# A change to a kernel

A Trainium2 kernel in raw Bass. Each change is traced through the code before it is run; then its result is given, and at the end why.

## The inputs

From the reference program:

~~~python
D_MODEL = 2048
BATCH = 1
SEQ = 256
DEPTH = 1
GLA_HEADS = 4
GLA_DK = 256
GLA_DV = 512
GLA_GATE_RANK = 16
GLA_GATE_TEMP = 16.0
GLA_CHUNK = 64
DSA_HEADS = 16
DSA_HEAD_DIM = 128
IDX_HEADS = 16
IDX_DIM = 64
DSA_TOPK = 256
DSA_QBLOCK = 128
MEM_LEN = 256
XATTN_HEADS = 4
XATTN_HEAD_DIM = D_MODEL // XATTN_HEADS
PEER_HEADS = 8
PEER_NKEYS = 128
PEER_NEXPERTS = PEER_NKEYS * PEER_NKEYS
PEER_KEY_DIM = 256
PEER_HALF = PEER_KEY_DIM // 2
PEER_TOPK = 16
PEER_BLOCK = 64
ROPE_THETA = 10000.0
RMS_EPS = 1e-6
IN_WIDTHS = (
    GLA_HEADS * GLA_DK,
    GLA_HEADS * GLA_DK,
    GLA_HEADS * GLA_DV,
    GLA_HEADS * GLA_DV,
    GLA_GATE_RANK,
    DSA_HEADS * DSA_HEAD_DIM,
    DSA_HEAD_DIM,
    DSA_HEAD_DIM,
    IDX_HEADS * IDX_DIM,
    IDX_DIM,
    IDX_HEADS,
    D_MODEL,
    D_MODEL,
)
IN_DIM = sum(IN_WIDTHS)
kernel_name = "hybrid_gla_dsa_peer_block"
_drawn_inputs = setup_inputs
def setup_inputs(seed: int = 0) -> dict:
    key = jax.random.key(seed)
    ks = jax.random.split(key, 24)
    f32 = jnp.float32
    D = D_MODEL
    L = DEPTH
    def nrm(k, shape, scale):
        return jax.random.normal(k, shape, f32) * scale
    def gain(k, shape):
        return 1.0 + 0.02 * jax.random.normal(k, shape, f32)
    return {
        "x": nrm(ks[0], (BATCH, SEQ, D), 1.0),
        "mem": nrm(ks[1], (BATCH, MEM_LEN, D), 1.0),
        "positions": jnp.broadcast_to(jnp.arange(SEQ, dtype=jnp.int32), (BATCH, SEQ)),
        "norm_mix_g": gain(ks[2], (L, D)),
        "w_in": nrm(ks[3], (L, D, IN_DIM), D ** -0.5),
        "gla_gate_w2": nrm(ks[4], (L, GLA_GATE_RANK, GLA_HEADS * GLA_DK), GLA_GATE_RANK ** -0.5),
        "gla_gate_b": nrm(ks[5], (L, GLA_HEADS * GLA_DK), 0.1),
        "gla_head_norm_g": gain(ks[6], (L, GLA_HEADS, GLA_DV)),
        "w_proj_gla": nrm(ks[7], (L, GLA_HEADS * GLA_DV, D), (GLA_HEADS * GLA_DV) ** -0.5),
        "w_proj_dsa": nrm(ks[8], (L, DSA_HEADS * DSA_HEAD_DIM, D), (DSA_HEADS * DSA_HEAD_DIM) ** -0.5),
        "w_out": nrm(ks[9], (L, D, D), D ** -0.5),
        "norm_x_g": gain(ks[10], (L, D)),
        "norm_mem_g": gain(ks[11], (L, D)),
        "w_xq": nrm(ks[12], (L, D, XATTN_HEADS * XATTN_HEAD_DIM), D ** -0.5),
        "w_xk": nrm(ks[13], (L, D, XATTN_HEADS * XATTN_HEAD_DIM), D ** -0.5),
        "w_xv": nrm(ks[14], (L, D, XATTN_HEADS * XATTN_HEAD_DIM), D ** -0.5),
        "w_xo": nrm(ks[15], (L, XATTN_HEADS * XATTN_HEAD_DIM, D), (XATTN_HEADS * XATTN_HEAD_DIM) ** -0.5),
        "norm_ffn_g": gain(ks[16], (L, D)),
        "peer_wq": nrm(ks[17], (L, D, PEER_HEADS * PEER_KEY_DIM), D ** -0.5),
        "peer_sub_keys": nrm(ks[18], (L, PEER_HEADS, 2, PEER_NKEYS, PEER_HALF), PEER_HALF ** -0.5),
        "peer_u": nrm(ks[19], (L, PEER_NEXPERTS, D), D ** -0.5),
        "peer_v": nrm(ks[20], (L, PEER_NEXPERTS, D), 0.5),
        "norm_final_g": gain(ks[21], (D,)),
    }
def setup_inputs(seed=0):
    import zlib
    import numpy as np
    out = dict(_drawn_inputs(seed))
    spreads = {}
    factors = {'gla_head_norm_g': 2.787,
     'norm_x_g': 4.819,
     'norm_mem_g': 3.886,
     'norm_final_g': 7.622,
     'norm_ffn_g': 5.867}
    for name, (base, spread) in spreads.items():
        noise = np.random.default_rng([zlib.crc32(name.encode()), seed]).standard_normal(out[name].shape)
        drawn = base * np.exp(spread * noise) if base else spread * noise
        out[name] = jnp.asarray(drawn.astype(out[name].dtype))
    for name, factor in factors.items():
        out[name] = (out[name] * factor).astype(out[name].dtype)
    return out
~~~

## The kernel

This version passes the check below. Parts that the changes do not touch are left out, as marked.

~~~python
from contextlib import ExitStack, contextmanager
import numpy as np
import concourse.bass as bass
from concourse import mybir
F32 = mybir.dt.float32
F32R = mybir.dt.float32r
I32 = mybir.dt.int32
U32 = mybir.dt.uint32
ALU = mybir.AluOpType
ACT = mybir.ActivationFunctionType
AX = mybir.AxisListType
P = 128
T = 256
TT = T // P
D = 2048
# ... lines 16 to 25 left out
PEER_H, NKEYS, PTOP = 8, 128, 16
GROUPS = TT * PEER_H
RING = 8
BATCH = 4
VCOLS = D // 2
LATE = (GROUPS - 2, GROUPS - 1)
EARLY = LATE[0]
LATE_UNIT = 32
# ... lines 34 to 72 left out
def constants():
# ... lines 74 to 76 left out
    for n, m in enumerate(LEVELS):
# ... lines 78 to 88 left out
        self.eng, self.sem, self.apart, self.base, self.n = eng, sem, apart, 0, 0
# ... lines 90 to 115 left out
def hybrid_block(nc, a):
    ctx = ExitStack()
    sems = {}
    def sem(name):
        if name not in sems:
            sems[name] = ctx.enter_context(nc.semaphore(name))
        return sems[name]
    base = (nc.sbuf_base + 63) // 64 * 64
    K = 1024
    def sb(name, shape, at, dt=F32):
        return nc.alloc_sbuf_tensor_at("b_" + name, [P] + list(shape), dt, offset=base + int(at))[:]
    RAW, HI, LO, ACTV, ATTN, HT, SCR, MRG, WRK, SML = (0, 32 * K, 48 * K, 64 * K, 96 * K, 128 * K, 144 * K, 160 * K,
# ... lines 128 to 134 left out
    att_lo = sb("att_lo", [KT, T], ATTN + 16 * K, F32R)
    hT = sb("hT", [KT, T], HT)
    scr = sb("scr", [KT, T], SCR)
    merged = sb("merged", [KT, T], MRG)
    xN = sb("xN", [TT, D], MRG)
    kcT = sb("kcT", [KT, T], MRG)
    vcN = sb("vcN", [TT, D], WRK)
    memN = sb("memN", [TT, D], SCR)
    memT = sb("memT", [KT, T], WRK)
    SMALLW = 3 * P + IDX_H + RANK
    ROWS = DH + IDX_H + RANK
    small_w = sb("small_w", [KT, SMALLW], ATTN)
    cos_d, sin_d, cos_i, sin_i = (sb(n, [T], WRK + k * K) for k, n in enumerate(("cos_d", "sin_d", "cos_i", "sin_i")))
    kiT = sb("kiT", [T], WRK + 4 * K)
    kdT = sb("kdT", [T], WRK + 5 * K)
    vdN = sb("vdN", [TT, DH], WRK + 6 * K)
    score = sb("score", [3 * P], WRK + 7 * K)
    sel_work = sb("sel_work", [3 * P], WRK + 8.5 * K)
    keep = sb("keep", [3 * P], WRK + 10 * K)
    relu = sb("relu", [2, 3 * P], WRK + 11.5 * K)
    idx_w = sb("idx_w", [TT, IDX_H], WRK + 14.5 * K)
    top8 = sb("top8", [8], WRK + 14.75 * K)
    pos_i = sb("pos_i", [T], WRK + 7 * K, I32)
    pos_f = sb("pos_f", [T], WRK + 8 * K)
    angle = sb("angle", [T], WRK + 9 * K)
    turns = sb("turns", [T], WRK + 10 * K)
    qbuf = sb("qbuf", [2, 2, T], SCR)
    swap = sb("swap", [2, T], SCR + 4 * K)
    rot = sb("rot", [2, T], SCR + 6 * K)
    probs = sb("probs", [4, 3, P], SCR + 8 * K)
    cum = sb("cum", [2 * GLA_H, T], WRK)
    attn = sb("attn", [3, P], WRK + 8 * K)
    decay = [sb(f"decay{n}", [2, T], WRK + (9.5 + 2 * n) * K) for n in range(2)]
    osq = sb("osq", [4, T], WRK + 9.5 * K)
    gz = sb("gz", [8, T], SCR)
    ge = sb("ge", [8, T], SCR + 8 * K)
    qg = sb("qg", [2, T], SCR)
    kg = sb("kg", [2, T], SCR + 2 * K)
    onorm = sb("onorm", [4, T], SCR)
    vg = sb("vg", [TT, DV], SCR + 4 * K)
    swish = sb("swish", [4, T], SCR + 8 * K)
    zlev = [sb("zlev0", [2, T], SCR + 12 * K), sb("zlev1", [2, T], SCR + 14 * K), sb("zlev2", [2, T], WRK + 13.5 * K)]
    qx = sb("qx", [2, 4, T], SCR)
    px = sb("px", [2, TT, T], SCR + 8 * K)
    pxT = sb("pxT", [2, TT, T], SCR + 12 * K)
    hN = sb("hN", [TT, D], WRK)
    xnN = sb("xnN", [TT, D], HT)
    skN = sb("skN", [2 * PEER_H, P], MRG)
    skT = sb("skT", [2 * PEER_H, P], MRG + 8 * K)
    qp = sb("qp", [2, 2, T], MRG)
    sims = sb("sims", [GROUPS, 2, NKEYS], SCR)
    R = MRG + 4 * K
    sc = sb("sc", [2, NKEYS], R)
    sc2 = sb("sc2", [2, NKEYS], R + K)
    cand = sb("cand", [PTOP, PTOP], R + 2 * K)
    cand2 = sb("cand2", [PTOP, PTOP], R + 3 * K)
    u_ring = sb("u_ring", [RING, D], ACTV)
    u_first = sb("u_first", [RING // 2, D], RAW)
    spread = sb("spread", [TT, NKEYS, P], RAW)
    late_row = [sb(f"late_row{n}", [D], RAW + n * 64 * K) for n in range(2)]
    late_sum = sb("late_sum", [D], RAW + 8 * K)
    row_hot = sb("row_hot", [RING, NKEYS], MRG)
    col_hot = sb("col_hot", [SPREAD, NKEYS], MRG + 8 * K)
    e_hi = sb("e_hi", [2, BATCH, T], MRG, F32R)
# ... lines 199 to 205 stand in the diff
    ones = sb("ones", [T], s1)
    gains = sb("gains", [G_ROWS], s1 + K)
    g_low = sb("g_low", [T], s1 + K + 384)
    rstd = sb("rstd", [T], s1 + 2 * K + 384)
    masked = sb("masked", [TT, P], s1 + 3 * K + 384)
    sg = sb("sg", [2, 2, T], s1 + 4 * K + 384)
    low_rows = sb("low_rows", [TT, RANK], s1 + 5 * K + 384)
    gain_rows = sb("gain_rows", [P], s1 + 4 * K + 384)
    w2 = sb("w2", [GLA_H * DK], WRK + 11.5 * K)
    isel_all = sb("isel_all", [2, GROUPS * PTOP], s1 + 4 * K + 384)
    w_all = sb("w_all", [GROUPS * PTOP], s1 + 6 * K + 384)
    turned = sb("turned", [3, T], SML + 4 * C_MASK)
    onehot = sb("onehot", [PTOP, PTOP], s1)
    idx_all = sb("idx_all", [GROUPS * PTOP], s1 + K + 384, U32)
    gates_all = sb("gates_all", [GROUPS * PTOP], s1 + 2 * K + 384)
    s0 = s1 + 3 * K + 384
    tv = sb("tv", [2, PTOP], s0)
    ti = sb("ti", [2, PTOP], s0 + 128, U32)
    tif = sb("tif", [2, PTOP], s0 + 256)
    cv = sb("cv", [PTOP], s0 + 384)
    ci = sb("ci", [PTOP], s0 + 448, U32)
    cpart = sb("cpart", [2, PTOP], s0 + 512, U32)
    cpartf = sb("cpartf", [2, PTOP], s0 + 640)
    s2 = s1 + 8 * K + 384
    negmax = sb("negmax", [8], s2)
    psums = sb("psums", [8], s2 + 32)
    prec = sb("prec", [8], s2 + 64)
    gsum = sb("gsum", [8], s2 + 96)
    stat = sb("stat", [8], s2 + 128)
    egate = sb("egate", [PTOP], s2 + 160)
    dots = sb("dots", [PTOP], s2 + 224)
    gelu = sb("gelu", [PTOP], s2 + 288)
    stage_place = sb("stage_place", [3, SPREAD], s2 + 672)
    late_dots = sb("late_dots", [4], s2 + 864)
    stage_idx = sb("stage_idx", [4, PTOP], s2 + 416, U32)
    assert base + s2 + 880 <= nc.sbuf_usable_end
    ident = consts[:, C_IDENT:C_IDENT + P]
    def const(n):
        return consts[:, n:n + 1]
    def mask(n):
        return consts[:, C_MASK + n * P:C_MASK + (n + 1) * P]
    bank = [nc.alloc_psum_tensor(f"bank{n}", [P, 512], F32)[:] for n in range(8)]
    proj = [bank[c].rearrange("p (n t) -> p n t", n=2) for c in range(2)]
    w_landed = [sem(f"w_landed{s}") for s in range(2 * UQ)]
    w_high = sem("w_high")
    w_split = sem("w_split")
    units_used = sem("units_used")
    bank_free = [sem(f"bank_free{c}") for c in range(2)]
    def unit(p, c, q=0):
        return 8 * p + 4 * c + q
    def halves(x, m):
        return x.rearrange("p a (n s m) -> p (a n) s m", s=2, m=m)
    def load_pair(sp, apart, p, sources):
        for c, (w, col) in enumerate(sources):
            rows = w.rearrange("(q k p) n -> q p k n", q=UQ, p=P)
            for q in range(UQ):
                apart(w_split, unit(p, c, q) - 2 * UQ + 1)
                sp.dma_start(raw[:, UQ * c + q], rows[q][:, :, bass.ds(col, CH)]).then_inc(w_landed[UQ * c + q], 16)
    def split_high(act, p, c):
        for q in range(UQ):
            act.wait_ge(w_landed[UQ * c + q], p * 16 + 16)
            wait(act, units_used, unit(p, c, q) - UQ + 1)
            act.activation(w_hi[:, q], raw[:, UQ * c + q], ACT.Copy).then_inc(w_high, 1)
    def split_low(dve, p, c):
        for q in range(UQ):
            dve.wait_ge(w_high, unit(p, c, q) + 1)
            dve.tensor_tensor(w_lo[:, q], raw[:, UQ * c + q], w_hi[:, q].bitcast(F32), ALU.subtract).then_inc(w_split, 1)
    def multiply(pe, p, c, hi, lo, tokens_out=False, operand=None):
        wait(pe, bank_free[c], p)
        for q in range(UQ):
            pe.wait_ge(w_split, unit(p, c, q) + 1)
            if operand is not None:
                operand_ready(pe, operand, q + 1)
            for n in range(2):
                for k in range(UK):
                    kt = UK * q + k
                    for t, (x, w) in enumerate(((hi, w_hi), (lo, w_hi), (hi, w_lo))):
# ... lines 283 to 286 left out
                        mm = pe.matmul(proj[c][:, n], lhs, rhs, start=(q == 0 and n == 0 and k == 0 and t == 0),
                                       stop=(q == UQ - 1 and k == UK - 1 and t == 2), skip_group_check=True)
# ... lines 289 to 291 left out
    def evacuating(eng, split, p, evac, last=False):
        split(eng, p, 1)
        evac(p, 0)
        if not last:
# ... lines 296 to 343 left out
    def operand_low(eng, tag, src, hi, lo, pool=False, quarters=range(4)):
        for q in quarters:
            if (q in LOW_BY_POOL[tag]) == pool:
                eng.wait_ge(sem("operand_high"), nth(OPERANDS, tag, 4) + q + 1)
                s = slice(4 * q, 4 * q + 4)
                eng.tensor_tensor(lo[:, s], src[:, s], hi[:, s].bitcast(F32), ALU.subtract
# ... lines 350 to 357 left out
        before = nth(TURNED, tag, 8)
# ... lines 359 to 366 left out
        before = nth(TURNED, tag, 8)
# ... lines 368 to 371 left out
    def row_tile(k, first=False):
# ... lines 373 to 389 left out
    def _(sp):
# ... lines 391 to 401 left out
        def stream(first, lo, hi, w, col=0):
# ... lines 403 to 415 left out
        for first, name in ((XK, "w_xk"), (WO, "w_out"), (XV, "w_xv"), (XQ, "w_xq"), (XO, "w_xo"), (PQ, "peer_wq")):
            stream(first, 0, 4, square(name))
        sp.wait_ge(sem("dotted"), PEER_H * PTOP)
        sp.wait_ge(sem("seeded"), 1)
        v_rows = a["peer_v"][0]
        def load_values(b, first=False):
            for n in range(4 * BATCH):
                if not (first and n < 4):
                    apart(sem("v_split"), b * 4 * BATCH + (n - 3))
                rows = v_rows[bass.ds(b * 2 * BATCH * P + n // 2 * P, P)]
                sp.dma_start(v_raw[n % 4], rows[:, n % 2 * VCOLS:(n % 2 + 1) * VCOLS]).then_inc(v_landed[n % 4], 16)
        load_values(0, first=True)
        with sp.Fori(1, NKEYS // (2 * BATCH)) as b:
            load_values(b)
        sp.wait_ge(sem("v_split"), 2 * NKEYS - 2)
# ... lines 431 to 438 left out
    def _(pool):
        apart = Apart(pool, sem("keep_ready"))
        def drop_hidden(out, in_, fill, done):
            pool.affine_select(out=out[:, 0:P], in_=in_[:, 0:P], compare_op=ALU.is_ge, fill=fill, base=0,
                               pattern=[[-1, P]], channel_multiplier=1)
            pool.affine_select(out=out[:, P:3 * P], in_=in_[:, P:3 * P], compare_op=ALU.is_ge, fill=fill, base=P,
                               pattern=[[-1, T]], channel_multiplier=1).then_inc(done, 1)
# ... lines 446 to 463 left out
        def gather_rows(g, slot, early=False, chunk=None):
# ... lines 465 to 469 left out
            for k in range(PTOP):
# ... lines 471 to 481 left out
                if chunk is not None and k % 4 == 3:
# ... lines 483 to 486 left out
        def mark_places(c, before, count=SPREAD, part=None):
# ... lines 488 to 494 left out
            for k in range(count) if part is None else range(4 * part, 4 * part + 4):
# ... lines 496 to 520 left out
        for n, g in enumerate(LATE):
# ... lines 522 to 526 left out
        def split_weights(b, slot):
            if b > 1:
                apart(sem("v_used"), (b - 1) * 2 * BATCH)
            w = spread[:, :, b * BATCH:(b + 1) * BATCH].rearrange("p a i t -> p i a t")
            hi, lo = (x[:, slot].rearrange("p i (a t) -> p i a t", a=TT) for x in (e_hi, e_lo))
            pool.tensor_copy(hi, w).then_inc(sem("e_high"), 1)
            apart(sem("e_high"), b)
            pool.tensor_tensor(lo, w, hi.bitcast(F32), ALU.subtract).then_inc(sem("e_split"), 1)
        pool.wait_ge(sem("spread_copied"), T // 4)
        first = LATE_UNIT // (2 * BATCH)
# ... lines 537 to 553 left out
        for b in range(first + 25, NKEYS // BATCH):
            split_weights(b, b % 2)
    @block.scalar
    def _(act):
# ... lines 558 to 574 left out
        for n, tab in enumerate((sin_d, cos_d, sin_i, cos_i)):
            act.wait_ge(sem("angles"), n + 1)
            act.activation(tab, tab, ACT.Sin).then_inc(sem("tables"), 1)
        def swap_halves(src, w, done):
# ... lines 579 to 581 left out
            ins.then_inc(done, 1)
# ... lines 583 to 597 left out
        def dsa_exp(j, par):
            for hh in range(2):
                n = 2 * par + hh
                act.wait_ge(sem("dsa_max"), j * 2 + hh + 1)
                for t, (lo, hi) in enumerate(((0, 1), (1, 3))):
# ... lines 603 to 644 left out
        def gate_step(first, gate_evac=sigmoid_gate):
# ... lines 646 to 773 left out
                    cross_copy_turned(h - 1)
            evacuating(act, split_high, XQ + h, evac)
        cross_exp(XH - 1)
        cross_high(XH - 2)
        cross_copy_turned(XH - 1)
        cross_high(XH - 1)
        run(XO, 0, 4, nothing)
        act.wait_ge(bank_free[1], PQ)
        squares(act, "h3", hT, (0, 2))
        for j in range(8):
            act.wait_ge(sem("rows_turned"), j + 1)
            act.activation(hN[:, j // 4, (j % 4) * 512:(j % 4 + 1) * 512], bank[2 + j % 4], ACT.Copy).then_inc(sem("h_rows"), 1)
        norm_root(act, "h3")
        operand_high(act, "h3", scr, att_hi)
        for n in range(4):
            act.wait_ge(sem("keys_turned"), n + 1)
            act.activation(skT[:, 4 * n:4 * n + 4], bank[2 + n].rearrange("p (g n) -> p g n", g=4), ACT.Copy
                           ).then_inc(sem("keys_ready"), 1)
        split_high(act, PQ, 1)
        operand_ready(act, "h3")
        for t in range(TT):
            act.wait_ge(sem("h_rows"), 8)
            act.activation(scr.rearrange("p k t -> p (k t)")[:, t * D:(t + 1) * D], hN[:, t], ACT.Square,
                           accum_out=gsum[:, t:t + 1]).then_inc(sem("row_squares"), 1)
        act.wait_ge(sem("row_squares"), 2)
        act.activation(stat[:, 0:2], gsum[:, 0:2], ACT.Sqrt, scale=1.0 / D, bias=const(EPSC)).then_inc(sem("row_root"), 1)
        def peer_pair(p, i, last=False):
            def evac(p, c):
                multiplied(act, p, c)
                wait(act, sem("peer_scored"), i * 2 - 2 + c + 1)
                act.activation(qp[:, c], proj[c], ACT.Copy).then_inc(bank_free[c], 1)
            if i > 0:
                split_high(act, p, 1)
            evac(p, 0)
            if not last:
                split_high(act, p + 1, 0)
            evac(p, 1)
            for c in range(2):
                act.wait_ge(sem("peer_scored"), i * 2 + c + 1)
                view = bank[2 + c].rearrange("p (s t n) -> p s t n", s=2, t=TT)
                for t in range(TT):
                    dst = sims[:, bass.ds(i * 2 + (t * PEER_H + c), 1)].rearrange("p g s n -> p (g s) n")
                    ins = act.activation(dst, view[:, :, t], ACT.Copy)
                ins.then_inc(sem("sims_ready"), 1)
        act.wait_ge(sem("keys_ready"), 4)
        def gate_exp(g):
            act.wait_ge(sem("cands_ready"), g + 1)
            act.activation(egate, cv, ACT.Exp, bias=stat[:, 4:5], accum_out=stat[:, 5:6]).then_inc(sem("gate_exped"), 1)
        def spread_out(c, t):
            for m in range(SPREAD // 4):
                act.wait_ge(sem("token_spread"), c * SPREAD + 4 * m + 4)
                act.activation(spread[:, t, :, bass.ds(c * SPREAD + (4 * m - t * P), 4)].rearrange("p i t -> p t i"),
                               bank[m % 2].rearrange("p (t i) -> p t i", t=4),
                               ACT.Copy).then_inc(sem("spread_copied"), 1)
        def turned_tables(t):
            act.wait_ge(sem("tables_in_bank"), t + 1)
            act.activation(turned[:, :, t * P:(t + 1) * P], bank[0][:, 0:3 * P].rearrange("p (n t) -> p n t", n=3), ACT.Copy
                           ).then_inc(sem("tables_turned"), 1)
        def expert_gelu(g):
            act.wait_ge(sem("dotted"), g * PTOP + PTOP)
            wait(act, sem("weights_ready"), g)
            act.activation(gelu, dots, ACT.Gelu_apprx_tanh).then_inc(sem("gelu_ready"), 1)
        def values_high(at, steps, first=False):
            for n in steps:
# ... lines 838 to 843 stand in the diff
        gate_exp(0)
        peer_pair(PQ + 2, 2)
        gate_exp(1)
        peer_pair(PQ + 3, 3, last=True)
        expert_gelu(0)
        gate_exp(2)
        gate_exp(3)
        with act.Fori(1, 8) as g:
            expert_gelu(g)
            gate_exp(g + 3)
        turned_tables(0)
        with act.Fori(8, EARLY - 1) as g:
            expert_gelu(g)
            gate_exp(g + 3)
            spread_out(g - 8, 0)
        expert_gelu(EARLY - 1)
        spread_out(EARLY - 1 - 8, 0)
        for c in range(ALONE, PEER_H):
            spread_out(c, 0)
        turned_tables(1)
        with act.Fori(8, GROUPS - 1) as c:
            spread_out(c, 1)
        values_high(0, range(2), first=True)
        spread_out(GROUPS - 1, 1)
        act.wait_ge(sem("spread_copied"), T // 4)
        act.activation(e_hi[:, 0].rearrange("p i (a t) -> p i a t", a=TT),
                       spread[:, :, 0:BATCH].rearrange("p a i t -> p i a t"), ACT.Copy).then_inc(sem("first_high"), 1)
        values_high(0, range(2, 16), first=True)
        values_high(4, range(16))
        for phase in range(4):
            with act.Fori(0, 4) as i:
                values_high(i * 3 + (LATE_UNIT // 4 + 12 * phase), range(12))
            if phase % 2 == 0:
                act.wait_ge(sem("late_dots"), 2 * phase + 4)
                act.activation(gelu, dots, ACT.Gelu_apprx_tanh).then_inc(sem("gelu_ready"), 1)
        with act.Fori(14, 16) as b:
            values_high(b * 4, range(16))
        for n in (0, 1, 4, 5, 2, 3, 6):
            act.wait_ge(sem("v_used"), 2 * NKEYS - 1 + n % 4 // 2)
            ins = act.activation(hN[:, n // 4, n % 4 * 512:(n % 4 + 1) * 512], bank[n], ACT.Square, accum_out=gsum[:, n:n + 1])
        ins.then_inc(sem("out_squares"), 1)
        act.wait_ge(sem("out_summed"), 1)
        act.activation(stat[:, 6:8], stat[:, 6:8], ACT.Sqrt, scale=1.0 / D, bias=const(EPSC)).then_inc(sem("out_root"), 1)
    @block.tensor
    def _(pe):
        pe.wait_ge(sem("consts_landed"), 16)
        for half in range(2):
            pe.wait_ge(sem(f"x_landed{half}"), 16)
            turn_in(pe, "x", xN, range(4 * half, 4 * half + 4))
        pe.wait_ge(sem("gains_landed"), 16 * 7)
        pe.transpose(bank[7][:, 0:G_ROWS], gain_rows[0:G_ROWS], ident[0:G_ROWS, 0:G_ROWS]).then_inc(sem("gains_turned"), 1)
        pe.wait_ge(sem("ones_ready"), 1)
        norm_sum(pe, "x")
        pe.wait_ge(sem("small_landed"), 16 * 6)
        pe.wait_ge(sem("copied_in"), 8)
        pe.wait_ge(sem("gains_ready"), 1)
        def small(out, lhs, rhs):
            for k in range(KT):
                normed(pe, "x", k // 4 + 1)
                mm = pe.matmul(out, lhs(k), rhs(k), start=(k == 0), stop=(k == KT - 1))
            return mm
        small(bank[2][:, 0:T], lambda k: small_w[:, k, 0:P], lambda k: scr[:, k]).then_inc(sem("small_done"), 1)
        small(bank[3][:, 0:T], lambda k: small_w[:, k, P:2 * P], lambda k: scr[:, k]).then_inc(sem("small_done"), 1)
# ... lines 907 to 941 left out
        def dsa_values(j, par):
            for hh in range(2):
# ... lines 944 to 946 left out
                pe.matmul(b[:, 0:T], vdN[:, 0], probs[:, n, 0:2], start=True, stop=False, skip_group_check=True)
                pe.matmul(b[:, P:T], vdN[:, 1], probs[:, n, 2], start=False, stop=True, skip_group_check=True
# ... lines 949 to 988 left out
        def gla_head(h):
# ... lines 990 to 1015 left out
            for e in range(4):
                b, o = bank[6 + e // 2], (e % 2) * T
                pe.matmul(b[:, o:o + T], vg[:, 0, e * P:(e + 1) * P], attn[:, 0:2], start=True, stop=False,
                          skip_group_check=True)
                mm = pe.matmul(b[:, o + P:o + T], vg[:, 1, e * P:(e + 1) * P], attn[:, 2], start=False, stop=True,
                               skip_group_check=True)
# ... lines 1022 to 1044 left out
        def run(first, lo, hi, hi_op, lo_op, tokens_out=False):
# ... lines 1046 to 1099 left out
        def turn_rows(steps):
            for j in steps:
                if j >= 4:
                    pe.wait_ge(sem("h_rows"), j - 3)
                t = j // 4
                for k in range(4):
                    mm = pe.transpose(bank[2 + j % 4][:, k * P:(k + 1) * P], hT[:, (j % 4) * 4 + k, t * P:(t + 1) * P], ident)
                mm.then_inc(sem("rows_turned"), 1)
        turn_rows(range(8))
        norm_sum(pe, "h3")
        for g in range(2 * PEER_H):
            if g % 4 == 0:
                pe.wait_ge(sem("h_rows"), 5 + g // 4)
            mm = pe.transpose(bank[2 + g // 4][:, (g % 4) * P:(g % 4 + 1) * P], skN[:, g], ident)
            if g % 4 == 3:
                mm.then_inc(sem("keys_turned"), 1)
        def peer_pair(i):
            for c in range(2):
                multiply(pe, i + PQ, c, att_hi, att_lo, operand="h3" if isinstance(i, int) else None)
            if isinstance(i, int):
                pe.wait_ge(sem("keys_ready"), 4)
            for c in range(2):
                pe.wait_ge(bank_free[c], i + PQ + 1)
                wait(pe, sem("sims_ready"), i * 2 + c - 1)
                for s in range(2):
                    for t in range(TT):
                        o = (s * TT + t) * NKEYS
                        mm = pe.matmul(bank[2 + c][:, o:o + NKEYS], qp[:, c, s, t * P:(t + 1) * P],
                                       skT[:, bass.ds(i * 4 + 2 * c + s, 1)].rearrange("p g n -> p (g n)"), start=True, stop=True)
                mm.then_inc(sem("peer_scored"), 1)
        peer_pair(0)
        with pe.Fori(1, 4) as i:
            peer_pair(i)
        def turn_tables(t):
            pe.wait_ge(sem("weights_ready"), min((t + 1) * PEER_H, EARLY))
            wait(pe, sem("spread_copied"), t * P // 4)
            for n, src in enumerate((isel_all[:, 0], isel_all[:, 1], w_all)):
                mm = pe.transpose(bank[0][:, n * P:(n + 1) * P], src[:, t * P:(t + 1) * P], ident)
            mm.then_inc(sem("tables_in_bank"), 1)
            pe.wait_ge(sem("tables_turned"), t + 1)
        def spread_weights(c, first=False, shared=False):
            for k in range(SPREAD):
                if k % 4 == 0 and not (first and k < 8):
                    pe.wait_ge(sem("spread_copied"), c * (SPREAD // 4) + (k // 4 - 1))
                if not shared:
                    pe.wait_ge(sem("places_marked"), c * SPREAD + k + 1)
                elif k < PLACES:
                    pe.wait_ge(sem("places_marked"), c * PLACES + (ALONE * (SPREAD - PLACES) + k + 1))
                elif k % 4 == 0:
                    pe.wait_ge(sem("more_places"), c * ((SPREAD - PLACES) // 4) + ((k - PLACES) // 4 + 1 - ALONE * (SPREAD - PLACES) // 4))
                if shared:
                    pe.wait_ge(sem("rows_ready"), c * SPREAD + (k + 1 - ALONE * SPREAD))
                else:
                    pe.wait_ge(sem("rows_marked"), c * SPREAD + k + 1)
                pe.matmul(bank[k // 4 % 2][:, k % 4 * P:(k % 4 + 1) * P], col_hot[:, k], row_hot[:, k % RING], start=True,
                          stop=True).then_inc(sem("token_spread"), 1)
        def seed(banks):
            for n in banks:
                mm = pe.matmul(bank[n], ident, hN[:, n // 4, n % 4 * 512:(n % 4 + 1) * 512], start=True, stop=False,
                               skip_group_check=True)
            return mm
        def values(b, first=False, last=False):
            for n in range(4 * BATCH):
                if first and n == 0:
# ... lines 1164 to 1178 stand in the diff
        turn_tables(0)
        spread_weights(0, first=True)
        with pe.Fori(1, ALONE) as c:
            spread_weights(c)
        with pe.Fori(ALONE, PEER_H) as c:
            spread_weights(c, shared=True)
        turn_tables(1)
# ... lines 1186 to 1192 stand in the diff
        pe.wait_ge(sem("late_used"), 4 * PTOP)
        for n in range(4):
            pe.matmul(bank[4 + n], ident, late_sum[:, n * 512:(n + 1) * 512], start=False, stop=False, skip_group_check=True)
        values(NKEYS // (2 * BATCH) - 1, last=True)
    @block.vector
    def _(dve):
        link = Chain(dve, sem("vector_step"), Apart(dve, sem("ones_ready")))
        dve.memset(ones, 1.0).then_inc(sem("ones_ready"), 1)
        dve.wait_ge(sem("copied_in"), 8)
        squares(dve, "x", hT, (1, 3), on_activation=False)
        sum_tiles(dve, "x")
        dve.wait_ge(sem("gains_ready"), 1)
        norm_scale(dve, link, "x", hT, G_MIX)
        operand_low(dve, "x", scr, act_hi, act_lo)
        split_low(dve, 0, 0)
        dve.wait_ge(sem("gains_landed"), 16 * 7)
        link(dve.tensor_copy(pos_f, pos_i))
        for inv, sin_t, cos_t in ((INV_D, sin_d, cos_d), (INV_I, sin_i, cos_i)):
            link(dve.tensor_scalar(angle, pos_f, const(inv), None, ALU.mult))
            for tab, shift in ((sin_t, 0.0), (cos_t, 0.25)):
                link(dve.tensor_scalar(turns, angle, 1.0 / (2 * np.pi), shift, ALU.mult, ALU.add))
                link(dve.tensor_scalar(turns, turns, ROUND, None, ALU.add))
                link(dve.tensor_scalar(turns, turns, ROUND, None, ALU.subtract))
                link(dve.scalar_tensor_tensor(out=tab, in0=turns, scalar=-TWO_PI_1, in1=angle, op0=ALU.mult, op1=ALU.add))
                link(dve.scalar_tensor_tensor(out=tab, in0=turns, scalar=-TWO_PI_2, in1=tab, op0=ALU.mult, op1=ALU.add))
                link(dve.scalar_tensor_tensor(out=tab, in0=turns, scalar=-TWO_PI_3, in1=tab, op0=ALU.mult, op1=ALU.add))
                link(dve.tensor_scalar(tab, tab, shift * 2 * np.pi, PI, ALU.add, ALU.min))
                dve.tensor_scalar(tab, tab, -PI, None, ALU.max).then_inc(sem("angles"), 1)
        dve.wait_ge(sem("tables"), 4)
        for tab, sgn in ((sin_d, SGN_D), (sin_i, SGN_I)):
            link(dve.tensor_scalar(tab, tab, const(sgn), None, ALU.mult))
        def rope(src, n, cos_t, sin_t, out, done, bank_done=None):
            wide = [P, n, T]
            ins = dve.tensor_tensor(rot[:, 0:n], src, cos_t.unsqueeze(1).broadcast_to(wide), ALU.mult)
            if bank_done is not None:
                ins.then_inc(bank_done, 1)
            link(dve.tensor_tensor(swap[:, 0:n], swap[:, 0:n], sin_t.unsqueeze(1).broadcast_to(wide), ALU.mult))
            dve.tensor_tensor(out, rot[:, 0:n], swap[:, 0:n], ALU.add).then_inc(done, 1)
        dve.wait_ge(sem("small_swapped"), 1)
        rope(bank[2][:, 0:T].unsqueeze(1), 1, cos_i, sin_i, kiT.unsqueeze(1), sem("small_roped"))
        dve.wait_ge(sem("small_swapped"), 2)
        rope(bank[3][:, 0:T].unsqueeze(1), 1, cos_d, sin_d, kdT.unsqueeze(1), sem("small_roped"))
        def index_add(s):
            if s == 0:
                dve.wait_ge(sem("small_copied"), 1)
            for h in range(4 * s, 4 * s + 4):
                dve.wait_ge(sem("idx_relued"), h + 1)
                wait(dve, sem("idx_added"), h)
                for t, (lo, hi) in enumerate(((0, P), (P, 3 * P))):
                    w = idx_w[:, t, h:h + 1]
                    if h == 0:
                        ins = dve.tensor_scalar(score[:, lo:hi], relu[:, 0, lo:hi], w, None, ALU.mult)
                    else:
                        ins = dve.scalar_tensor_tensor(out=score[:, lo:hi], in0=relu[:, h % 2, lo:hi], scalar=w,
                                                       in1=score[:, lo:hi], op0=ALU.mult, op1=ALU.add)
                ins.then_inc(sem("idx_added"), 1)
        def select():
            dve.wait_ge(sem("hidden_dropped"), 1)
            for lo, hi in ((0, P), (P, 3 * P)):
                if lo == P:
                    split_low(dve, DQ + 1, 0)
                for _ in range(TOPK // 8):
                    link(dve.max(top8, sel_work[:, lo:hi]))
                    link(dve.match_replace(sel_work[:, lo:hi], top8, sel_work[:, lo:hi], TAKEN))
            dve.tensor_scalar(score, sel_work, 2 * HIDDEN, None, ALU.is_le).then_inc(sem("selected"), 1)
        def dsa_softmax(j, par):
            if isinstance(j, int) and j == 0:
                dve.wait_ge(sem("keep_ready"), 1)
                link(dve.tensor_scalar(keep, keep, 1.0, -NEG, ALU.subtract, ALU.mult))
            for hh in range(2):
# ... lines 1263 to 1266 left out
                for t, (lo, hi) in enumerate(((0, 1), (1, 3))):
# ... lines 1268 to 1272 left out
            for hh in range(2):
# ... lines 1274 to 1276 left out
                for t, (lo, hi) in enumerate(((0, 1), (1, 3))):
# ... lines 1278 to 1280 left out
        def dsa_low(j):
            for hh in range(2):
                dve.wait_ge(sem("dsa_high"), j * 2 + hh + 1)
                o = bass.ds(j * 2 + hh, 1)
                dve.tensor_tensor(att_lo[:, o], bank[6 + hh][:, 0:T].unsqueeze(1), att_hi[:, o].bitcast(F32), ALU.subtract
# ... lines 1286 to 1333 left out
        link(dve.scalar_tensor_tensor(out=gz.rearrange(flat), in0=gz.rearrange(flat), scalar=0.0, in1=ge.rearrange(flat),
                                      op0=ALU.min, op1=ALU.subtract))
# ... lines 1336 to 1343 left out
        def gla_head(h):
            def level_diff(lev):
# ... lines 1346 to 1348 left out
                dve.tensor_tensor(decay[lev % 2].rearrange(blocks, m=2 * m), c, c[:, :, m - 1:m].broadcast_to([P, T // m, 2 * m]),
                                  ALU.subtract).then_inc(sem("gla_diff"), 1)
# ... lines 1351 to 1405 left out
            dve.tensor_tensor(att_lo[:, o], onorm, att_hi[:, o].bitcast(F32), ALU.subtract).then_inc(sem("gla_operand"), 1)
# ... lines 1407 to 1431 left out
        def run(first, lo, hi, evac=None):
# ... lines 1433 to 1461 left out
        def cross_low(h):
            dve.wait_ge(sem("cross_high"), h + 1)
            for n in range(2):
                o = slice(4 * h + 2 * n, 4 * h + 2 * n + 2)
                ins = dve.tensor_tensor(act_lo[:, o], bank[6 + n].rearrange("p (e t) -> p e t", e=2), act_hi[:, o].bitcast(F32),
                                        ALU.subtract)
# ... lines 1468 to 1488 left out
        operand_low(dve, "h3", scr, att_hi, att_lo, quarters=(2, 3))
        def norm_rows(t):
            if t == 0:
                dve.wait_ge(sem("row_root"), 1)
                link(dve.reciprocal(stat[:, 2:4], stat[:, 0:2]))
                dve.wait_ge(sem("ffn_gain_landed"), 16 * TT)
            link(dve.scalar_tensor_tensor(out=xnN[:, t], in0=hN[:, t], scalar=stat[:, 2 + t:3 + t], in1=xnN[:, t], op0=ALU.mult,
                                          op1=ALU.mult))
        def top16(*rows):
            link(*[dve.max(v[:, 0:8], src) for v, i, src, rest in rows])
            link(*[dve.max_index(i[:, 0:8], v[:, 0:8], src) for v, i, src, rest in rows],
                 *[dve.match_replace(rest, v[:, 0:8], src, TAKEN) for v, i, src, rest in rows])
            link(*[dve.max(v[:, 8:16], rest) for v, i, src, rest in rows])
            link(*[dve.max_index(i[:, 8:16], v[:, 8:16], rest) for v, i, src, rest in rows])
        wide = [P, PTOP, PTOP]
        iota = consts[:, C_IOTA:C_IOTA + PTOP].unsqueeze(1).broadcast_to(wide)
        def route(g):
            at = bass.ds(g * PTOP, PTOP)
            link(dve.tensor_copy(sc, sims[:, bass.ds(g, 1)].rearrange("p g s n -> p (g s) n")))
            top16(*[(tv[:, s], ti[:, s], sc[:, s], sc2[:, s]) for s in range(2)])
            wait(dve, sem("gate_exped"), g)
            link(dve.tensor_copy(tif, ti),
                 dve.tensor_tensor(cand, tv[:, 0].unsqueeze(2).broadcast_to(wide), tv[:, 1].unsqueeze(1).broadcast_to(wide),
                                   ALU.add))
            top16((cv, ci, cand.rearrange("p a b -> p (a b)"), cand2.rearrange("p a b -> p (a b)")))
            dve.tensor_scalar(stat[:, 4:5], cv[:, 0:1], -1.0, None, ALU.mult).then_inc(sem("cands_ready"), 1)
            link(dve.tensor_scalar(cpart[:, 0], ci, 4, None, ALU.logical_shift_right),
                 dve.tensor_scalar(cpart[:, 1], ci, PTOP - 1, None, ALU.bitwise_and))
            link(dve.tensor_copy(cpartf, cpart))
            hot = (onehot, cand2)
            link(*[dve.tensor_tensor(hot[s], cpartf[:, s].unsqueeze(2).broadcast_to(wide), iota, ALU.is_equal)
                   for s in range(2)])
            link(*[dve.tensor_tensor(hot[s], hot[s], tif[:, s].unsqueeze(1).broadcast_to(wide), ALU.mult) for s in range(2)])
            link(*[dve.tensor_reduce(isel_all[:, s, at], hot[s], AX.X, ALU.add) for s in range(2)])
            dve.scalar_tensor_tensor(out=idx_all[:, at], in0=isel_all[:, 0, at], scalar=float(NKEYS), in1=isel_all[:, 1, at],
                                     op0=ALU.mult, op1=ALU.add).then_inc(sem("routed"), 1)
            dve.wait_ge(sem("gate_exped"), g + 1)
            link(dve.reciprocal(stat[:, 5:6], stat[:, 5:6]))
            link(dve.tensor_scalar(gates_all[:, at], egate, stat[:, 5:6], None, ALU.mult))
        def dot_rows(g, t):
            for k in range(PTOP):
                dve.wait_ge(u_landed[k % RING], g * 32 + (k // RING + 1) * 16)
                u = row_tile(k, first=isinstance(g, int) and g == 0)
                dve.tensor_tensor_reduce(u, u, xnN[:, t], 1.0, 0.0, ALU.mult, ALU.add, dots[:, k:k + 1]
                                         ).then_inc(sem("dotted"), 1)
        def weigh(g):
            at = bass.ds(g * PTOP, PTOP)
            dve.wait_ge(sem("gelu_ready"), g + 1)
            dve.tensor_tensor(w_all[:, at], gelu, gates_all[:, at], ALU.mult).then_inc(sem("weights_ready"), 1)
        def mark_rows(c):
            if isinstance(c, int):
                dve.wait_ge(sem("tables_turned"), c // PEER_H + 1)
            for k in range(SPREAD):
                if k == PLACES:
                    dve.wait_ge(sem("token_spread"), c * SPREAD)
                    for j in range(PLACES, SPREAD, 4):
                        dve.tensor_tensor(col_hot[:, j:j + 4], consts[:, C_IOTA:].unsqueeze(1).broadcast_to([P, 4, NKEYS]),
                                          turned[:, 1, bass.ds(c * SPREAD + j, 4)].unsqueeze(2).broadcast_to([P, 4, NKEYS]),
                                          ALU.is_equal).then_inc(sem("more_places"), 1)
                dve.wait_ge(sem("token_spread"), c * SPREAD + (k + 1 - RING))
                token = bass.ds(c * SPREAD + k, 1)
                dve.tensor_scalar(row_hot[:, k % RING], consts[:, C_IOTA:], turned[:, 0, token], turned[:, 2, token],
                                  ALU.is_equal, ALU.mult).then_inc(sem("rows_ready"), 1)
# ... lines 1552 to 1560 stand in the diff
                for k in range(4):
                    at = i * 3 + (LATE_UNIT // 4 + 12 * phase)
                    values_low(at, (3 * k,))
                    dve.wait_ge(sem(f"late_landed{k % 2}"), i * 32 + (phase * 128 + k // 2 * 16 + 16))
                    row = late_row[k % 2]
                    if phase % 2 == 0:
                        dve.tensor_tensor_reduce(row, row, xnN[:, 1], 1.0, 0.0, ALU.mult, ALU.add, late_dots[:, k:k + 1]
                                                 ).then_inc(sem("late_used"), 1)
                    else:
                        dve.wait_ge(sem("late_used"), i * 4 + (phase * PTOP + k))
                        dve.scalar_tensor_tensor(out=late_sum, in0=row, scalar=w_all[:, bass.ds(i * 4 + (g * PTOP + k), 1)],
                                                 in1=late_sum, op0=ALU.mult, op1=ALU.add).then_inc(sem("late_used"), 1)
                    values_low(at, (3 * k + 1, 3 * k + 2))
                    if phase % 2 == 0 and k == 3:
                        dve.wait_ge(sem("late_used"), i * 4 + (phase * PTOP + 4))
                        dve.tensor_copy(dots[:, bass.ds(i * 4, 4)], late_dots).then_inc(sem("late_dots"), 1)
                        dve.wait_ge(sem("late_dots"), i + (2 * phase + 1))
        run(PQ, 0, 1, nothing)
        norm_rows(0)
        run(PQ, 1, 2, nothing)
        dve.wait_ge(sem("sims_ready"), 1)
        route(0)
        split_low(dve, PQ + 2, 1)
        norm_rows(1)
        split_low(dve, PQ + 3, 0)
        dve.wait_ge(sem("sims_ready"), 2)
        route(1)
        evacuating(dve, split_low, PQ + 3, nothing, last=True)
        dot_rows(0, 0)
        link(dve.memset(w_all[:, EARLY * PTOP:], 0.0))
        dve.wait_ge(sem("sims_ready"), PEER_H)
        route(2)
        weigh(0)
        route(3)
        with link.loop(1, 8, ROUTE_PER) as g:
            dot_rows(g, 0)
            route(g + 3)
            weigh(g)
        with link.loop(8, EARLY - 1, ROUTE_PER) as g:
            dot_rows(g, 1)
            route(g + 3)
            weigh(g)
        dot_rows(EARLY - 1, 1)
        weigh(EARLY - 1)
        for c in range(ALONE, PEER_H + 1):
            mark_rows(c)
        with dve.Fori(9, GROUPS) as c:
            mark_rows(c)
        values_low(0, range(2), first=True)
        dve.wait_ge(sem("first_high"), 1)
        hi, lo = (x[:, 0].rearrange("p i (a t) -> p i a t", a=TT) for x in (e_hi, e_lo))
        dve.tensor_tensor(lo, spread[:, :, 0:BATCH].rearrange("p a i t -> p i a t"), hi.bitcast(F32), ALU.subtract
                          ).then_inc(sem("first_split"), 1)
        values_low(0, range(2, 16), first=True)
        values_low(4, range(16))
        for n, g in enumerate(LATE):
            late_rows(g, 2 * n)
            if n == 0:
                dve.wait_ge(sem("e_split"), 7)
                link(dve.memset(late_sum, 0.0))
            weigh(g)
            dve.wait_ge(sem("weights_ready"), g + 1)
            late_rows(g, 2 * n + 1)
        with dve.Fori(14, 16) as b:
            values_low(b * 4, range(16))
        dve.wait_ge(sem("v_used"), 2 * NKEYS)
# ... lines 1627 to 1657 left out
~~~

## The check

Each version is built for the chip and then run in the instruction-level simulator with its race detector on. The run must end, and the outputs must be finite and agree with the reference within bounds. A version can fail by a data race, a semaphore race, a deadlock, NaN or inf, wrong values, a read of memory that it has not written, or a refusal by the build. The simulator fills memory that was never written with NaN and refuses most reads of bytes that still belong to an earlier tile.

## Change 1, to the kernel above

~~~diff
--- before.py
+++ after.py
@@ -199,7 +199,7 @@
     e_lo = sb("e_lo", [2, BATCH, T], MRG + 8 * K, F32R)
     v_raw = [sb(f"v_raw{n}", [VCOLS], (HT if n < 2 else WRK + 4 * K) + n % 2 * 4 * K + n // 2 * 4 * K) for n in range(4)]
     v_hi = sb("v_hi", [2, VCOLS], SCR, F32R)
-    v_lo = sb("v_lo", [2, VCOLS], SCR + 8 * K, F32R)
+    v_lo = [sb(f"v_lo{n}", [VCOLS], at, F32R) for n, at in enumerate((SCR + 8 * K, SCR + 12 * K, WRK, WRK + 4 * K))]
     gfin = sb("gfin", [D], HT)
     consts = sb("consts", [C_END], SML)
     s1 = SML + 4 * ((C_END + 7) // 8 * 8)
@@ -838,6 +838,7 @@
                 act.wait_ge(v_landed[n % 4], at * 16 + (n // 4 + 1) * 16)
                 if not (first and n < 2):
                     act.wait_ge(sem("v_high_used"), at * 4 + (n - 1))
+                    act.wait_ge(sem("v_split"), at * 4 + (n - 1))
                 act.activation(v_hi[:, n % 2], v_raw[n % 4], ACT.Copy).then_inc(sem("v_high"), 1)
         peer_pair(PQ, 0)
         peer_pair(PQ + 1, 1)
@@ -1164,15 +1165,17 @@
                     pe.wait_ge(sem("first_split"), 1)
                 elif n % (2 * BATCH) == 0:
                     pe.wait_ge(sem("e_split"), b * 2 + n // (2 * BATCH))
-                pe.wait_ge(sem("v_split"), b * 4 * BATCH + n + 1)
+                pe.wait_ge(sem("v_high"), b * 4 * BATCH + n + 1)
                 slot, i, v = n // (2 * BATCH), n // 2 % BATCH, n % 2
-                for parts, x, done in (((e_hi, e_lo), v_hi, "v_high_used"), ((e_hi,), v_lo, "v_used")):
+                for parts, x, done in (((e_hi, e_lo), v_hi[:, v], "v_high_used"), ((e_hi,), v_lo[n % 4], "v_used")):
+                    if done == "v_used":
+                        pe.wait_ge(sem("v_split"), b * 4 * BATCH + n + 1)
                     for t in range(TT):
                         for e in parts:
                             for m in range(2):
                                 mm = pe.matmul(bank[4 * t + 2 * v + m], e[:, slot, i, t * P:(t + 1) * P],
-                                               x[:, v, m * 512:(m + 1) * 512], start=False,
-                                               stop=(last and n >= 4 * BATCH - 2 and x is v_lo), skip_group_check=True)
+                                               x[:, m * 512:(m + 1) * 512], start=False,
+                                               stop=(last and n >= 4 * BATCH - 2 and done == "v_used"), skip_group_check=True)
                     mm.then_inc(sem(done), 1)
         pe.wait_ge(sem("sims_ready"), PEER_H)
         seed(range(2, 8)).then_inc(sem("seeded"), 1)
@@ -1186,7 +1189,7 @@
         with pe.Fori(8, GROUPS) as c:
             spread_weights(c, shared=True)
         pe.wait_ge(sem("spread_copied"), T // 4)
-        seed(range(2))
+        seed(range(2)).then_inc(sem("seeded"), 1)
         values(0, first=True)
         with pe.Fori(1, NKEYS // (2 * BATCH) - 1) as b:
             values(b)
@@ -1552,9 +1555,11 @@
         def values_low(at, steps, first=False):
             for n in steps:
                 dve.wait_ge(sem("v_high"), at * 4 + n + 1)
-                if not (first and n < 2):
-                    dve.wait_ge(sem("v_used"), at * 4 + (n - 1))
-                dve.tensor_tensor(v_lo[:, n % 2], v_raw[n % 4], v_hi[:, n % 2].bitcast(F32), ALU.subtract
+                if first and n == 2:
+                    dve.wait_ge(sem("seeded"), 2)
+                if not (first and n < 4):
+                    dve.wait_ge(sem("v_used"), at * 4 + (n - 3))
+                dve.tensor_tensor(v_lo[n % 4], v_raw[n % 4], v_hi[:, n % 2].bitcast(F32), ALU.subtract
                                   ).then_inc(sem("v_split"), 1)
         def late_rows(g, phase):
             with dve.Fori(0, 4) as i:
~~~

### Trace

1. The hunks in order.
- Allocation: `v_lo` goes from one [2, 1024] F32R tensor at SCR+8K to four [1024] tensors at SCR+8K, SCR+12K, WRK and WRK+4K.
- ACT `values_high`: a second wait, on `v_split`, before `v_hi[:, n % 2]` is rewritten.
- PE `values`: the hi products wait on `v_high`, and the lo products wait on `v_split`. The lo operand is `v_lo[n % 4]`. The `stop` test is reworded.
- PE `seed(range(2))` now increments `seeded`, to 2.
- DVE `values_low`: a wait for `seeded` >= 2 at first n == 2, a `v_used` wait moved from n-1 to n-3, and destination `v_lo[n % 4]`.

2. Layout. Each `v_lo` is 1024 x 4 = 4K. `v_raw` evaluates to HT and HT+4K for 0 and 1. Slot 2 is WRK+4K+0+4K = WRK+8K, and slot 3 is WRK+4K+4K+4K = WRK+12K. The new tensors cover WRK..WRK+8K and meet neither of them. `v_hi` is SCR..SCR+8K, so `v_lo[0]` and `v_lo[1]` are the old bytes. `e_hi` and `e_lo` lie in MRG. No new address space is taken, because `hN` already spans WRK..WRK+16K.

3. Who still reads `hN` at WRK..WRK+8K when DVE writes there? `seed` reads `hN[:, n // 4, n % 4 * 512:...]`. Banks 0 and 1 read WRK..WRK+4K, which is `v_lo[2]`. Banks 2 and 3 read WRK+4K..WRK+8K, which is `v_lo[3]`. Banks 4 to 7 read the upper 8K. The first seed call gives `seeded` = 1 and the second gives 2, each on its last matmul, and the Trainium skill says matmuls start and complete in program order. DVE at n=2 waits for `seeded` >= 2, and n=3 follows that wait on the same queue. Both reads are over. Steps 0 and 1 write SCR only and do not need it.

4. Other earlier readers and writers of `hN` are the ACT copies (`h_rows`), the ACT squares (`row_squares`, then `row_root`), and DVE `norm_rows`. `norm_rows` waits on `row_root` and is linked, long before `values_low`. These are ordered.

5. Can the `seeded` change disturb SP? SP waits `seeded` >= 1 before `load_values(0)`. Only the first seed call can meet that, since the second is later on the same PE queue. `v_raw` 2 and 3 overlay `hN[:, 1]`, read by banks 4 to 7, which are covered by 1. No printed line clears the semaphore.

6. `v_hi` reuse. PE now reads `v_hi` before the split of the same step, so `v_high_used` no longer implies that DVE has read it. At n=2 ACT waits `v_high_used` >= 1 and `v_split` >= 1: PE has finished the hi products of step 0 and DVE has finished step 0. At at=8, n=5 (step 37) both waits are >= 36, which covers step 35, the previous owner of slot 1. At step 255 both are >= 254, covering step 253. Steps 0 and 1 are first writes. The added wait replaces exactly the order that was lost.

7. `v_lo` reuse. For n=4 of the first batch the wait is `v_used` >= 1, so step 0 on slot 0 is done. For at=4, n=0 (step 16) the wait is >= 13, step 12 done. In the late loop at=8, k=0: step 32 waits >= 29, step 28 done. Inside that loop steps go 3k, 3k+1, 3k+2, so all twelve run in order. Each trip is 12 steps, a multiple of four, and `at * 4` is too, so `n % 4` names the same slot on PE, where step = 16b + n. Step 255 waits >= 252, step 251 done.

8. `v_raw` reuse. SP waits `v_split` >= 16b + n - 3, meaning step n-4 has been split. DVE split it only after `v_high` for that step, so ACT's read is done too. This still holds. The `gfin` load over HT waits `v_split` >= 254, covering steps 252 and 253, the last users of `v_raw` 0 and 1.

9. PE reads. Step 0 waits `first_split`, then `v_high` >= 1, reads `v_hi[:, 0]` with `e_hi` and `e_lo`, then waits `v_split` >= 1 and reads `v_lo[0]`. Step 255 waits 256 for each. The data is written before each read. Shapes: `x[:, m*512:(m+1)*512]` with x of [P, 1024] gives 512 columns, one bank. Both operands remain F32R. The DVE subtract has three [P, 1024] operands in SBUF, all starting at partition 0.

10. Accumulation. All value matmuls have `start=False` after the seeds. `done == "v_used"` picks the same products as `x is v_lo` did. The sum per bank still has hi.hi, lo.hi and hi.lo in the same order.

11. `e_hi` and `e_lo` reuse. Pool waits `v_used` >= (b-1)*8 before overwriting slot b%2. That count is the last lo product of batch b-2, later on PE than its hi products. For b=2 it is 8. This is closed by in-order completion.

12. Does the looser DVE wait expose something else? By its `v_used` wait alone, DVE may now run up to four steps ahead of PE. Other DVE writes in that span carry their own waits: `late_sum` waits `e_split` >= 7, the late rows wait `late_landed`, and `dots` uses `late_dots` and `gelu_ready`. The write of `e_lo` slot 0 waits `first_high`, which follows `spread_copied` >= 64. The lines between 537 and 553 on Pool are left out.

13. Can a cycle form? At the start ACT does steps 0 and 1, then `spread_out(15, 1)`; DVE does steps 0 and 1, then `first_high`. PE finishes spreading, seeds banks 0 and 1 after `spread_copied` >= 64, and waits `first_split`. None of these needs step 2. DVE step 2 needs `seeded` = 2, already issued by PE before any values wait, and `v_high` >= 3. ACT step 2 needs PE step 0 hi and DVE step 0. PE step 0 needs `first_split`, `v_high` 1 and `v_split` 1. Apart from `first_split`, every edge here points to an earlier step or, within one step, from DVE to ACT or from PE to both. Later, ACT step n needs DVE n-2, DVE n needs PE n-4, and PE n needs ACT n and DVE n. Before phase 1 ACT waits `late_dots` >= 4, and from ACT DVE's phase 0 needs only the `v_high` of its 48 splits, which ACT has already given. There is no cycle.

14. The tail. ACT squares write `hN` once more, now over the new `v_lo` bytes. n=0 and n=1 write WRK..WRK+4K, `v_lo[2]`, whose last reader is step 254, and the wait is `v_used` >= 255. n=2 and n=3 write WRK+4K..WRK+8K, `v_lo[3]`, last read by step 255, and the wait is >= 256. Entries 4 and 5 write over `v_raw[2]`, whose split is implied by 255. PE step 255 writes banks 2, 3, 6 and 7 while ACT reads 0, 1, 4 and 5, so no bank is shared. The final DVE lines start after `v_used` >= 256; the rest is left out.

15. Weighing. No printed line leaves a fault. The riskiest new access is the DVE write of `v_lo[2]` over the `hN` bytes that seed banks 0 and 1, closed by `dve.wait_ge(sem("seeded"), 2)`. Next is the `v_hi` rewrite, closed by the added `v_split` wait. What remains is the left-out lines. The forecast is that the version passes.

Verdict before the run: it passes the check (chance of passing: 90 in 100).

### Result

The version passed the check. It also gave the right result on a Trainium2 chip.

## Why change 1 passed

A near version failed with a data race:

~~~text
RaceCondition: Single-core race (core 0)
WRITE(b_v_hi_128) without proper synchronization with prior op READ(b_v_hi_128) which is DVE instruction #2243, but this WRITE is only synchronized with DVE instructions through #2242.
Prior Instruction I-18667 : DVE TensorTensor wait:S[seeded]>=2 out=[dt.float32r@b_v_lo2_131_set:[[1024, 128], [1, 1024]]] in=[dt.float32@b_v_raw2_126_set:[[1024, 128], [1, 1024]], dt.float32@b_v_hi_128_set:[[2048, 128], [1, 1024]]] op=AluOpType.subtract  update:S[v_split]++1
[cut]
~~~

From that version to this one:

~~~diff
--- before.py
+++ after.py
@@ -839,4 +839,5 @@
                 if not (first and n < 2):
                     act.wait_ge(sem("v_high_used"), at * 4 + (n - 1))
+                    act.wait_ge(sem("v_split"), at * 4 + (n - 1))
                 act.activation(v_hi[:, n % 2], v_raw[n % 4], ACT.Copy).then_inc(sem("v_high"), 1)
         peer_pair(PQ, 0)
~~~

The edit is weakest at the rewrite of `v_hi[:, n % 2]`. Both the PE hi products and the DVE subtract read that slot. PE now waits only for `v_high` before its hi products, so `v_high_used` no longer shows that DVE has read the slot in the same step. The added `act.wait_ge(sem("v_split"), at * 4 + (n - 1))` restores that order.

The near version lacks this line. Its message names the DVE subtract with `wait:S[seeded]>=2`, output `b_v_lo2` and input `b_v_raw2`, which is step 2 reading `v_hi` slot 0. The unprinted writer is likely ACT's step 4. It waits `v_high_used` >= 3, reached after PE's hi products of step 2. PE had by then waited only for `v_split` >= 2 and `first_split`, so step 2's subtract (#2243) is unordered, as "only synchronized with DVE instructions through #2242" says. With the line, step 4 also waits `v_split` >= 3.

The other new risk is `v_lo[2]` and `v_lo[3]` over the `hN` bytes that seed banks 0 to 3. The second `seeded` increment and `dve.wait_ge(sem("seeded"), 2)` close it. The skill's rule that matmuls complete in program order makes an increment on the last seed matmul sufficient. The need for the `v_split` wait comes from the code and the message.

The trace in hindsight. The forecast was right. Step 6 decided it: `v_high_used` "no longer implies that DVE has read it", and the added wait "replaces exactly the order that was lost"; the near version's race confirms this. Recounted: step 37 waits 36, step 255 waits 254, `v_lo` at step 16 waits 13 and at step 255 waits 252. Step 15 ranks the `v_lo[2]` overlay first and the `v_hi` rewrite second, though both were closed by the right lines. Steps 12 and 14 rested in part on left-out lines of Pool and of the end of DVE; the pass settles those doubts for the simulator, and the correct chip run agrees.

To carry over. When a consumer's wait is moved from the last of two stages to the first, recheck every reuse of a buffer that the consumer and the last stage both read. The consumer's done-count may no longer cover the other reader, and the writer's waits must cover both.
